# A change to a kernel

A Trainium2 kernel in raw Bass. Each change is traced through the code before it is run; then its result is given, and at the end why.

## The inputs

From the reference program:

~~~python
D_MODEL = 1024
BATCH = 1
SEQ = 512
DEPTH = 2
CHUNK = 64
Q_BLOCK = 128
N_MIXERS = 2
DIFF_HEADS = 8
DIFF_HEAD_DIM = D_MODEL // (2 * DIFF_HEADS)
SB_HEADS = 16
SB_HEAD_DIM = D_MODEL // SB_HEADS
N_GROUPS = 4
EXPERTS_PER_GROUP = 8
N_EXPERTS = N_GROUPS * EXPERTS_PER_GROUP
TOP_K = 2
EXPERT_HIDDEN = D_MODEL // 2
MOE_BLOCK = 128
RMS_EPS = 1e-6
SUBLN_EPS = 1e-5
MEM_LEN = 256
EPS = 1e-6
GLA_HEADS = 4
GLA_DV = 96
GLA_DK = 48
GLA_QK = GLA_HEADS * GLA_DK
GLA_WIDTH = GLA_HEADS * GLA_DV
GLA_GATE_RANK = 16
GLA_TAU = 16.0
GLA_CHUNK = 64
CONV_WIDTH = 256
CONV_K = 3
MLA_HEADS = 6
MLA_NOPE = 64
MLA_ROPE = 32
MLA_V = 64
MLA_Q_RANK = 256
MLA_KV_RANK = 256
MLA_WIDTH = MLA_HEADS * MLA_V
ROPE_BASE = 10000.0
D_MIX = GLA_WIDTH + CONV_WIDTH + MLA_WIDTH
MEM_HEADS = 4
MEM_HEAD_DIM = 128
MEM_INNER = MEM_HEADS * MEM_HEAD_DIM
IN_WIDTH = sum(IN_SPLITS)
_drawn_inputs = setup_inputs
def setup_inputs(seed=0):
    out = dict(first_inputs(seed))
    for name, value in second_inputs(seed + 1).items():
        if name != "x":
            out[name + "_2"] = value
    return out
def setup_inputs(seed=0):
    import zlib
    import numpy as np
    out = dict(_drawn_inputs(seed))
    spreads = {}
    factors = {'norm1_g': 3.373,
     'diff_lambda_k1': 8.0,
     'diff_lambda_q2': 8.0,
     'diff_subln_g': 3.934,
     'router_group_b': 5.185,
     'router_expert_b': 3.932,
     'gla_b_gate_2': 8.0,
     'gla_norm_2': 5.772,
     'mla_q_norm_2': 8.0,
     'mla_kv_norm_2': 8.0,
     'norm_xattn_2': 8.0,
     'norm_mem_2': 8.0,
     'norm_final_2': 2.826}
    for name, (base, spread) in spreads.items():
        noise = np.random.default_rng([zlib.crc32(name.encode()), seed]).standard_normal(out[name].shape)
        drawn = base * np.exp(spread * noise) if base else spread * noise
        out[name] = __import__('jax').numpy.asarray(drawn.astype(out[name].dtype))
    for name, factor in factors.items():
        out[name] = (out[name] * factor).astype(out[name].dtype)
    return out
~~~

## The kernel

This version passes the check below. Parts that the changes do not touch are left out, as marked.

~~~python
import math
from contextlib import ExitStack
import numpy as np
import concourse.bass as bass
from concourse import mybir
F32 = mybir.dt.float32
F32R = mybir.dt.float32r
I32 = mybir.dt.int32
ALU = mybir.AluOpType
ACT = mybir.ActivationFunctionType
AX = mybir.AxisListType.X
P = 128
D = 1024
S = 512
T = S // P
KD = D // P
DEPTH = 2
BANK = 512
BANKS = 8
SLOTS = 4
SLOT = 4096
NEG = -1e30
BIG = float(1 << 20)
DIFF_HEADS = 8
DIFF_LAMBDA_INIT = 0.8 - 0.6 * math.exp(0.0)
SB_HEADS = 16
# ... lines 27 to 34 left out
MAX_BLOCKS = EXPERTS + MORE_BLOCKS
MIN_PAIRS = EXPERTS // 2
MAX_PAIRS = MAX_BLOCKS // 2
TABLE = MAX_BLOCKS + 4
MEM = 256
MT = MEM // P
GH, GDK, GDV, CHUNK = 4, 48, 96, 64
GQK, GV = GH * GDK, GH * GDV
CW = 256
# ... lines 44 to 46 left out
XH, XD = 4, 128
# ... lines 48 to 86 left out
    at, n = {}, 0
    for name, a in parts.items():
        at[name] = (n, a.shape[1])
# ... lines 90 to 94 left out
        self.kind, self.arg, self.fill, self.load, self.turn, self.residual = kind, arg, fill, load, turn, residual
        self.scaled, self.grouped, self.tiles_before = scaled, grouped, tiles_before
        self.updates = updates
def attention_steps(heads, ahead, per_head):
    steps = heads * T
# ... lines 100 to 117 left out
def diff_fills():
    numbered = [what_s for what_s in diff_order() if what_s[0] != "mod_rest"]
    return {what_s: n for n, what_s in enumerate(numbered)}
def project_fills():
    at, fills = 0, {}
# ... lines 123 to 137 left out
def gla_fill(stage, what, h, part=0):
# ... lines 139 to 157 left out
N_LATE = 2 + 4 + 9
def plan_stages():
    kinds = []
    for layer in range(DEPTH):
        kinds += [("mod", layer), ("norm", ("first1", layer)), ("qkv", layer),
# ... lines 163 to 180 stand in the diff
    }
    readers = {
# ... lines 183 to 189 stand in the diff
        plan.append(Stage(kind, arg, fill, len(last_reader), seen.get(kind, 0), residual,
                          scaled, grouped, tiles, updates))
# ... lines 192 to 201 stand in the diff
        for r in readers.get(kind, []):
            last_reader += [fill + r] * (2 if (kind, arg) in UNITS else 1)
        if kind in ("attn_out", "mix_out", "x_out"):
            residual = ("fills", fill)
        if kind in ("combine", "final"):
# ... lines 207 to 210 left out
def build_program(nc, x, c, norm1_g, norm2_g, ada_w, ada_b, diff_w_in, diff_w_out,
# ... lines 212 to 219 left out
    plan, last_reader = plan_stages()
    ctx = ExitStack()
    with ctx:
        def sbuf(name, shape, dtype=F32):
            return ctx.enter_context(nc.sbuf_tensor(name, shape, dtype))
        def semaphore(name):
            return ctx.enter_context(nc.semaphore(name))
# ... lines 227 to 230 left out
        XN, XN_R = twofold("normed_by_token", [P, T, D])
        HT, HT_R = twofold("normed_by_feature", [P, KD, S])
        BIGA, BIGA_R = twofold("projections", [P, T * 3136])
        RING, RING_R = twofold("weight_ring", [P, SLOTS, SLOT])
        X = sbuf("residual", [P, T, D])
        GB = sbuf("gates", [P, 2, D])
        SCR, SCR_R = twofold("scratch", [P, 6144])
        CON = sbuf("constants", [P, TABLE_WIDTH])
        COLS = sbuf("columns", [P, 4, KD])
        GCOL = sbuf("gain_columns", [P, 10, KD])
# ... lines 241 to 248 left out
        ident = const("ident")
        ones = const("ones")
        SUMSQ = sbuf("sum_of_squares", [P, 32])
        RSTD = sbuf("reciprocal_rms", [P, 32])
        QUERY_SCALE = RSTD[:, 16:16 + T]
        MX = sbuf("row_max", [P, 4, 2])
        SUM = sbuf("row_sum", [P, 4, 2])
# ... lines 256 to 258 left out
        SUBG = sbuf("subln_gain", [P, 2])
# ... lines 260 to 263 left out
        WTS = sbuf("expert_weights", [P, 2, T])
# ... lines 265 to 277 left out
        at = table_at["alibi"][0]
        CWT = CON[:, at:at + 3 * CW].rearrange("p (j n) -> p j n", j=3)
        RG = sbuf("rank_gains", [P, 2, 2])
# ... lines 281 to 286 stand in the diff
        inputs_in = semaphore("inputs_in")
        dve_done = semaphore("dve_done")
        act_done = semaphore("act_done")
        pool_done = semaphore("pool_done")
        def full_wait(eng, n):
            eng.wait_ge(bank_full[n % BANKS], n // BANKS + 1)
        def drained_wait(eng, n):
            eng.wait_ge(bank_drained[n % BANKS], n // BANKS + 1)
        def free_wait(eng, n):
            if n >= BANKS:
                eng.wait_ge(bank_drained[n % BANKS], n // BANKS)
        def loaded_wait(eng, u):
            eng.wait_ge(slot_loaded[u % SLOTS], 16 * (u // SLOTS + 1))
        def bank(n):
            return PS[:, n % BANKS, :]
        def slot(u, width, k=KD):
            return RING[:, u % SLOTS, 0:k * width].rearrange("p (k n) -> p k n", k=k)
        def residual_wait(eng, stage, t=None):
            if stage.residual is None:
                return
            how, n = stage.residual
            tiles = range(T) if t is None else [t]
            if how == "updates":
                eng.wait_ge(residual_written, n - T + 1 + tiles[-1])
            else:
                for tile in tiles:
                    drained_wait(eng, n + 2 * tile)
                    drained_wait(eng, n + 2 * tile + 1)
# ... lines 315 to 317 left out
        sumsq_ready = semaphore("sumsq_ready")
        rstd_ready = semaphore("rstd_ready")
        xn_ready = semaphore("xn_ready")
# ... lines 321 to 333 left out
        negmax_ready = semaphore("negmax_ready")
        diff_exp = semaphore("diff_exp")
# ... lines 336 to 344 left out
        o_full = semaphore("o_full")
# ... lines 346 to 353 left out
# ... lines 354 to 359 stand in the diff
# ... lines 360 to 375 left out
        late_inputs_in = semaphore("late_inputs_in")
        stored = semaphore("stored")
        PARTS = 6
        class Blocks:
            def __init__(self, layer):
# ... lines 381 to 397 left out
# ... lines 398 to 411 stand in the diff
        xn_halves = xn_d.rearrange("s (h n) -> (s h) n", h=2)
        y_halves = y_d.rearrange("s (h n) -> (s h) n", h=2)
        MOD_ROW = [SCR[:, 4096 + BANK * n:4096 + BANK * (n + 1)] for n in range(2)]
# ... lines 415 to 427 stand in the diff
            return SCR[:, 3072 + BANK * (s % 2):3072 + BANK * (s % 2 + 1)]
# ... lines 429 to 441 left out
        LATENT_AT = 8
# ... lines 443 to 458 left out
        GATES = ((C_GGATE, GV), (C_CGATE, CW), (C_MGATE, MH * MV))
# ... lines 460 to 473 left out
        at = 0
# ... lines 475 to 494 left out
        def RT(name):
            return ROUTE[name]
        def gains(stage):
            which, layer = stage.arg
            if which == "first1":
# ... lines 500 to 507 stand in the diff
                h, j = divmod(k, KD // 2)
                return slice(BANK * h + j, BANK * (h + 1), KD // 2)
# ... lines 510 to 520 left out
        STICK_AT = [0, 512, 1024, 896]
# ... lines 522 to 533 left out
        def by_row(w, n0, n1):
            return w[:, n0:n1].rearrange("(p k) n -> p k n", p=P)
# ... lines 536 to 540 left out
        def whole_loads(stage):
# ... lines 542 to 552 left out
            if stage.kind == "latent_up":
                return [(MH * MQ, 2, by_row(mla_w_uq_2[layer], 0, MH * MQ)),
                        (MH * (NOPE + MV), 2, by_row(mla_w_ukv_2[layer], 0, MH * (NOPE + MV)))]
            if stage.kind == "mix_out":
# ... lines 557 to 564 stand in the diff
        HT_HIGH = SCR_R[:, 0:KD * S].rearrange("p (k s) -> p k s", k=KD)
        HT_LOW = HT_R.rearrange("p (k s) -> p k s", k=KD)
        def unit_width(stage, i):
            return BANK
# ... lines 569 to 575 stand in the diff
        def _(sp):
            def bias_row(g):
                layer, cols = mod_group(g)
                sp.dma_start(MOD_BIAS, ada_b[layer:layer + 1, cols]).then_inc(bias_row_in, 16)
# ... lines 580 to 592 left out
            def stage_of(kind, layer):
                return next(stage for stage in plan if (stage.kind, stage.arg) == (kind, layer))
            for stage in plan:
# ... lines 596 to 650 left out
                for n, load in enumerate(weight_loads(stage)):
# ... lines 652 to 671 left out
                    sp.dma_start(slot(u, width, k), src).then_inc(slot_loaded[u % SLOTS], 16)
                if stage.kind == "diff":
                    for g in (1, 2):
                        group_stored(sp, g)
# ... lines 676 to 684 stand in the diff
# ... lines 685 to 692 left out
                    for n in range(2 * PARTS):
                        if n < 2 * SLOTS and n % 2 == 0:
# ... lines 695 to 702 stand in the diff
                    sp.wait_ge(blocks_ready, layer + 1)
                    later_pairs = sp.value_load(CTRL[0:1, MAX_BLOCKS + 1:MAX_BLOCKS + 2], min_val=MIN_PAIRS - 1, max_val=MAX_PAIRS - 1)
                    with sp.Fori(0, later_pairs) as b:
                        for i in range(2):
                            e = sp.value_load(CTRL[0:1, bass.ds(2 * b + (i + 3), 1)], min_val=0, max_val=EXPERTS - 1)
# ... lines 708 to 714 stand in the diff
                last.then_inc(bank_full[n % BANKS], 1)
            pe.wait_ge(inputs_in, 16 * N_FIRST)
            for stage in plan:
                f0, u0, layer = stage.fill, stage.load, stage.arg
# ... lines 719 to 767 left out
                if stage.kind == "qkv":
                    for j in range(24):
                        if j % 4 == 0:
                            w_high, w_low = unit_ready(j // 4)
                        cols = slice((j % 4) * P, (j % 4 + 1) * P)
                        if j < 16:
                            split_fill(f0 + j, bank(f0 + j), lambda k: (w_high[:, k, cols], w_low[:, k, cols]),
                                       lambda k: (HT_HIGH[:, k, :], HT_LOW[:, k, :]))
# ... lines 776 to 787 stand in the diff
                        n = f0 + j
# ... lines 789 to 805 stand in the diff
                        drained_wait(pe, n)
# ... lines 807 to 917 left out
                if stage.kind == "route":
# ... lines 919 to 929 left out
                    for t in range(T):
                        for j in range(t + 1):
                            pe.matmul(bank(f0 + 1)[:, t * EXPERTS:(t + 1) * EXPERTS], const("before") if j == t else ones, a[:, j, :], start=j == 0, stop=j == t)
# ... lines 933 to 943 stand in the diff
# ... lines 944 to 952 left out
                    with pe.Fori(0, n_pairs) as b:
                        for i in range(2):
# ... lines 955 to 973 left out
                            for h in range(2):
                                w = PART_AT[PARTS * i + 4 + h].rearrange("p (k n) -> p k n", k=2)
                                pe.wait_ge(s.loaded[PARTS * i + 4 + h], 16 * b + 16)
                                for j in range(2):
                                    for half in range(2):
# ... lines 979 to 985 stand in the diff
                        w_high, w_low = unit_ready(j)
                        for t in range(T):
                            n, cols = made["chunk", j, t], slice(t * P, (t + 1) * P)
# ... lines 989 to 1025 left out
                if stage.kind in ("latent", "xattn"):
                    order, heads, _, span, dv, _ = soft_plan(stage)
# ... lines 1028 to 1033 stand in the diff
                    for (what, s), n in made.items():
                        h, i = divmod(s, T)
                        free_wait(pe, n)
                        if what in ("turn_q", "turn_k"):
                            src = QM if what == "turn_q" else KM
# ... lines 1039 to 1141 left out
        def _(act):
# ... lines 1143 to 1147 left out
            def drained(instruction, n):
                instruction.then_inc(bank_drained[n % BANKS], 1)
# ... lines 1150 to 1174 left out
            act.activation(CCOL[:, 1, :], CCOL[:, 0, :], ACT.Exp, scale=-1.0).then_inc(act_prepared, 1)
            for stage in plan:
                f0, layer = stage.fill, stage.arg
                if stage.kind == "qkv" and layer == 0:
# ... lines 1179 to 1196 stand in the diff
                        for t in range(T):
                            act.wait_ge(xn_ready, stage.tiles_before + t + 1)
# ... lines 1199 to 1204 stand in the diff
                        n = f0 + k
                        if k % 2 == 0:
                            full_wait(act, n)
                            bias = 0.0 if shift is None else shift[:, k:k + 1]
                            drained(act.activation(HT[:, k, 0:tiles * P], bank(n)[:, 0:tiles * P], ACT.Identity, bias=bias, scale=gain[:, k:k + 1]), n)
# ... lines 1210 to 1214 left out
                if stage.kind == "qkv":
                    for j in range(8):
# ... lines 1217 to 1219 left out
# ... lines 1220 to 1225 stand in the diff
                            unit_high(stage, 5 + j // T)
                        full_wait(act, n)
                        drained(act.copy(V[:, j % T, (j // T) * BANK:(j // T + 1) * BANK], bank(n)), n)
# ... lines 1229 to 1280 left out
                if stage.kind in ("otrans", "mtrans", "xtrans"):
                    for c in range(XH if stage.kind == "xtrans" else KD):
# ... lines 1283 to 1287 left out
                        if product_after(stage):
                            drained_wait(act, n)
                            act.copy(HT_HIGH[:, c, :], HT[:, c, :]).then_inc(chunk_high, 1)
                if stage.kind == "route":
                    act.wait_ge(group_shift, layer + 1)
# ... lines 1293 to 1298 stand in the diff
                    n_pairs = act.value_load(CTRL[0:1, 0:1], min_val=MIN_PAIRS, max_val=MAX_PAIRS)
                    act.sem_inc(s.y_out, 1)
                    with act.Fori(0, n_pairs) as b:
                        for i in range(2):
                            act.wait_ge(s.used, 2 * PARTS * b + (PARTS * i + 2))
                            act.activation(GE, PS[:, 1, 0:HIDDEN // 2], ACT.Exp, scale=-1.0).then_inc(s.gate_exp, 1)
                            act.wait_ge(s.hidden_turned, 2 * b + (i + 1))
                            act.copy(HIDT.rearrange("p j h s -> p (j h s)"), PS[:, 3, 0:2 * P]).then_inc(s.hidden_ready, 1)
# ... lines 1307 to 1323 stand in the diff
                            n = made["chunk", j, t]
                            full_wait(act, n)
                            if j == t == 0:
                                act.wait_ge(rstd_ready, stage.scaled)
                            drained(act.activation(PR[:, t, at:at + width], bank(n), ACT.Identity, scale=RSTD[:, t:t + 1]), n)
# ... lines 1329 to 1422 left out
        def _(pool):
# ... lines 1424 to 1428 left out
            def rstd(n, width, eps, ready, at=0):
                settle(pool.tensor_scalar(RSTD[:, at:at + n], SUMSQ[:, at:at + n], 1.0 / width, eps, ALU.mult, ALU.add))
                pool.tensor_tensor(RSTD[:, at:at + n], RSTD[:, at:at + n], const("minus_half")[:, 0:n], ALU.pow).then_inc(ready, 1)
# ... lines 1432 to 1445 left out
            def store_group(g):
                layer, cols = mod_group(g)
                pool.dma_start(mod_d[layer, cols].rearrange("(j n) -> j n", j=MOD_CHUNKS), MOD_ROW[g % 2][0:P:32, :]).then_inc(mod_stored[g % 2], 16)
# ... lines 1449 to 1454 stand in the diff
                        rstd(T, D, 1e-6, pool_done)
                        own[0] += 1
                        pool.wait_ge(pool_done, own[0])
                        pool.tensor_scalar(QUERY_SCALE, RSTD[:, 0:T], XD ** -0.5, None, ALU.mult).then_inc(rstd_ready, 1)
# ... lines 1459 to 1537 left out
        def _(dve):
# ... lines 1539 to 1543 left out
            def drained(instruction, n):
                instruction.then_inc(bank_drained[n % BANKS], 1)
# ... lines 1546 to 1560 left out
            for stage in plan:
# ... lines 1562 to 1611 left out
                if stage.kind == "qkv":
                    unit_low_half(stage, 1)
                    unit_low_half(stage, 2)
                    for j in range(8):
                        if j % T == 0:
                            unit_low_half(stage, 3 + j // T)
# ... lines 1618 to 1623 stand in the diff
                        drained(dve.tensor_copy(V[:, j % T, (j // T) * BANK:(j // T + 1) * BANK], bank(n)), n)
                if stage.kind == "diff":
                    made = {what_s: f0 + n for what_s, n in diff_fills().items()}
                    steps = DIFF_HEADS * T
# ... lines 1628 to 1705 left out
                if stage.kind in ("attn_out", "mix_out", "x_out"):
                    if stage.kind == "attn_out":
                        dve.wait_ge(mod_gates_in, 32 * (layer + 1))
                    for t in range(T):
                        for half in range(2):
                            n = f0 + 2 * t + half
                            cols = slice(half * BANK, (half + 1) * BANK)
                            full_wait(dve, n)
                            if stage.kind == "attn_out":
# ... lines 1715 to 1720 stand in the diff
# ... lines 1721 to 1784 left out
                            dve.tensor_scalar(RT("places")[:, 2 * t + j, :].rearrange("p (h s) -> p h s", h=2), const("iota").unsqueeze(1).to_broadcast([P, 2, ROWS]),
                                              RT("places_of")[:, j, t:t + 1], None, ALU.is_equal)
                            last = dve.tensor_scalar(RT("blocks")[:, 2 * t + j, :], const("iota")[:, 0:TABLE], RT("blocks_of")[:, j, t:t + 1],
                                                     const("row_id")[:, 2 * t + j:2 * t + j + 1], ALU.is_equal, ALU.mult)
# ... lines 1789 to 1797 left out
                    settle(dve.tensor_scalar_add(pairs, pairs, ROUNDER))
# ... lines 1799 to 1809 stand in the diff
                    dve.scalar_tensor_tensor(TABI[:, 0, :], RT("source"), 2.0, half, ALU.mult, ALU.add)
                    dve.scalar_tensor_tensor(TABI[:, 1, :], RT("target"), 2.0, half, ALU.mult, ALU.add).then_inc(blocks_ready, 1)
                if stage.kind == "experts":
# ... lines 1813 to 1822 left out
                    with dve.Fori(0, n_pairs) as b:
                        for i in range(2):
# ... lines 1825 to 1832 left out
                            dve.tensor_tensor(HID, GR, PS[:, 2, 0:HIDDEN // 2], ALU.mult).then_inc(s.hidden, 1)
                            dve.wait_ge(s.rows_turned, 2 * b + (i + 2))
# ... lines 1835 to 1846 stand in the diff
                def rotate(dst1, dst2, x1, x2, cos, sin, tmp):
# ... lines 1848 to 1851 left out
                    return dve.tensor_tensor(dst2, tmp[2], tmp[3], ALU.add)
# ... lines 1853 to 1858 stand in the diff
                            n = made["chunk", j, t]
                            full_wait(dve, n)
                            if (j, t) == (0, 1):
                                dve.wait_ge(rstd_ready, stage.scaled)
# ... lines 1863 to 1900 left out
                if stage.kind == "latent_up":
# ... lines 1902 to 1916 left out
                    dve.drain().then_inc(mixer_up, 1)
                if stage.kind == "xq":
# ... lines 1919 to 1932 stand in the diff
                    steps = heads * T
                    def turned_k(r):
                        if stage.kind == "latent" and r % T == 0 and r < steps:
                            nk = made["turn_k", r]
                            full_wait(dve, nk)
# ... lines 1938 to 1943 stand in the diff
                            L, n = span(r % T), made["scores", r]
# ... lines 1945 to 2059 left out
~~~

## The check

Each version is built for the chip and then run in the instruction-level simulator with its race detector on. The run must end, and the outputs must be finite and agree with the reference within bounds. A version can fail by a data race, a semaphore race, a deadlock, NaN or inf, wrong values, a read of memory that it has not written, or a refusal by the build. The simulator fills memory that was never written with NaN and refuses most reads of bytes that still belong to an earlier tile.

## Change 1, to the kernel above

~~~diff
--- before.py
+++ after.py
@@ -163,18 +163,18 @@
                   ("diff" if layer == 0 else "stick", layer)]
         if layer == 0:
             kinds += [("otrans", 0)]
-        kinds += [("attn_out", layer), ("norm", ("first2", layer)), ("route", layer), ("experts", layer),
-                  ("combine", layer)]
+        kinds += [("memory", layer), ("attn_out", layer), ("norm", ("first2", layer)), ("route", layer),
+                  ("experts", layer), ("xkv", layer), ("combine", layer)]
     kinds += [("final", 0)]
     for layer in range(DEPTH):
         kinds += [("norm", ("mix", layer)), ("project", layer), ("latent_up", layer), ("latent", layer),
                   ("gla", layer), ("conv", layer), ("mtrans", layer), ("mix_out", layer),
-                  ("norm", ("xattn", layer)), ("xq", layer), ("norm", ("mem", layer)), ("xkv", layer),
+                  ("norm", ("xattn", layer)), ("xq", layer),
                   ("xattn", layer), ("xtrans", layer), ("x_out", layer)]
     kinds += [("final", 1)]
     fills = {
         "mod": 1, "norm": KD, "qkv": 24, "diff": len(diff_fills()), "stick": 0, "otrans": KD,
-        "attn_out": 8, "route": 3, "experts": 0, "combine": 0, "final": 0,
+        "attn_out": 8, "memory": 0, "route": 3 + KD // 2, "experts": 0, "combine": 0, "final": 0,
         "project": len(project_fills()), "latent_up": 4 * T, "latent": MH * (2 + 3 * T),
         "gla": 8 + GH * 6, "conv": 2, "mtrans": KD, "mix_out": 8,
         "xq": XH, "xkv": XH + MT, "xattn": 3 * XH * T, "xtrans": XH, "x_out": 8,
@@ -183,7 +183,7 @@
         "diff": [diff_fills()["mod", g] for g in range(1, MOD_GROUPS) for _ in range(MOD_CHUNKS)], "attn_out": [6, 7],
         "qkv": [T * j + T - 1 for j in range(3 * D // BANK)],
         "project": [project_fills()["chunk", j, T - 1] for j in range(len(IN_CHUNKS))], "latent_up": [2 * T - 1, 4 * T - 1],
-        "mix_out": [6, 7], "xq": [XH - 1], "xkv": [XH - 1, XH + MT - 1], "x_out": [7],
+        "mix_out": [6, 7], "xq": [XH - 1], "x_out": [7],
     }
     plan, last_reader, fill, seen, residual, updates, scaled, grouped, tiles = [], [], 0, {}, None, 0, 0, 0, 0
     for kind, arg in kinds:
@@ -192,10 +192,12 @@
         plan[-1].units = UNITS.get((kind, arg), 0)
         plan[-1].units_before = sum(stage.units for stage in plan[:-1])
         plan[-1].splits_before = KD * sum(stage.units > 0 for stage in plan[:-1])
-        scaled += kind in ("norm", "final")
+        scaled += kind in ("norm", "memory", "final")
         grouped += kind in ("otrans", "latent_up", "gla")
         if kind == "norm" and arg[0] not in UNSCALED:
-            tiles += MT if arg[0] == "mem" else T
+            tiles += T
+        if kind == "memory":
+            tiles += MT
         seen[kind] = seen.get(kind, 0) + 1
         if (kind, arg) == ("mod", 1):
             continue
@@ -281,6 +283,7 @@
         xn_d = nc.dram_tensor("xn_rows", [S, D], F32, kind="Internal").ap()
         mod_d = nc.dram_tensor("modulation", [DEPTH, 6 * D], F32, kind="Internal").ap()
         y_d = nc.dram_tensor("y_rows", [2 * S, D], F32, kind="Internal").ap()
+        memory_d = nc.dram_tensor("memory_keys_values", [DEPTH, P, XH * MEM + MT * XH * XD], F32, kind="Internal").ap()
         bank_full = [semaphore(f"bank_full{n}") for n in range(BANKS)]
         bank_drained = [semaphore(f"bank_drained{n}") for n in range(BANKS)]
         slot_loaded = [semaphore(f"slot_loaded{n}") for n in range(SLOTS)]
@@ -354,6 +357,9 @@
         blocks_ready = semaphore("blocks_ready")
         xn_stored = semaphore("xn_stored")
         experts_over = semaphore("experts_over")
+        expert_banks_over = semaphore("expert_banks_over")
+        memory_in = semaphore("memory_in")
+        memory_stored = semaphore("memory_stored")
         rows_back = [semaphore(f"rows_back{t}") for t in range(T)]
         weighted = semaphore("weighted")
         gain_in = semaphore("gain_in")
@@ -398,14 +404,14 @@
                 self.hidden_ready = s("hidden_ready")
                 self.y_out = s("y_out")
         blocks = [Blocks(layer) for layer in range(DEPTH)]
-        XG = BIGA[:, 0:512]
-        XGT = BIGA[:, 512:1024].rearrange("p (j h s) -> p j h s", j=4, h=2)
-        HID = BIGA[:, 1024:1280]
-        HIDT = BIGA[:, 1280:1536].rearrange("p (j h s) -> p j h s", j=2, h=2)
-        YB = BIGA[:, 1536:2048]
-        GE = BIGA[:, 2048:2304]
-        GR = BIGA[:, 2304:2560]
-        Y2 = BIGA[:, 0:8192].rearrange("p (j t n) -> p j t n", j=2, t=T)
+        XG = SCR[:, 0:512]
+        XGT = SCR[:, 512:1024].rearrange("p (j h s) -> p j h s", j=4, h=2)
+        HID = SCR[:, 1024:1280]
+        HIDT = SCR[:, 1280:1536].rearrange("p (j h s) -> p j h s", j=2, h=2)
+        YB = SCR[:, 1536:2048]
+        GE = SCR[:, 2048:2304]
+        GR = SCR[:, 2304:2560]
+        Y2 = [XN, HT.rearrange("p (t a) n -> p t (a n)", t=T)]
         PART = SLOT // 2
         PART_AT = [RING[:, n // 2, PART * (n % 2):PART * (n % 2 + 1)] for n in range(2 * SLOTS)]
         PART_AT += [buf.rearrange("p a n -> p (a n)")[:, PART * n:PART * (n + 1)] for buf in (HT, XN) for n in range(2)]
@@ -415,13 +421,20 @@
         MOD_BIAS = GB[0:1].rearrange("p a n -> p (a n)")
         MOD_WIDTH = MOD_CHUNKS * BANK
         FIRST_ADA = [buf[:, n:n + SLOT].rearrange("p (k n) -> p k n", k=2) for buf, n in ((BIGA, 0), (BIGA, SLOT), (BIGA, 2 * SLOT), (SCR, 0))]
-        MEMT = BIGA[:, 4096:6144].rearrange("p (t n) -> p t n", t=MT)
+        MEM_W = [BIGA[:, SLOT * n:SLOT * (n + 1)].rearrange("p (k n) -> p k n", k=KD) for n in range(2)]
+        MEMT = BIGA[:, 8192:10240].rearrange("p (t n) -> p t n", t=MT)
+        MEM_OUT = BIGA[:, 8192:10240]
+        MEM_K = MEM_OUT[:, 0:XH * MEM].rearrange("p (h s) -> p h s", h=XH)
+        MEM_V = MEM_OUT[:, XH * MEM:].rearrange("p (t n) -> p t n", t=MT)
+        MEMHT = BIGA[:, 10240:12288].rearrange("p (k s) -> p k s", k=KD)
+        MEM_AT = 24
         QM = SCR[:, 0:2304].rearrange("p (t h n) -> p t h n", t=T, h=MH)
         KM = SCR[:, 2304:4608].rearrange("p (t h n) -> p t h n", t=T, h=MH)
         VM = SCR[:, 4608:6144].rearrange("p (t h n) -> p t h n", t=T, h=MH)
         XQT = BIGA[:, 0:2048].rearrange("p (h s) -> p h s", h=XH)
         XKT = BIGA[:, 2048:3072].rearrange("p (h s) -> p h s", h=XH)
         XV = BIGA[:, 3072:4096].rearrange("p (t n) -> p t n", t=MT)
+        XKV = BIGA[:, 2048:4096]
         def SA(s):
             return SCR[:, 1024 * (s % 3):1024 * (s % 3 + 1)].rearrange("p (m n) -> p m n", m=2)
         def AT(s):
@@ -500,8 +513,6 @@
                 return X, T, COLS[:, 1, :], COLS[:, 0, :]
             if which == "first2":
                 return X, T, COLS[:, 3, :], COLS[:, 2, :]
-            if which == "mem":
-                return MEMT, MT, GCOL[:, 8 + layer, :], None
             return X, T, GCOL[:, {"mix": 4, "xattn": 6}[which] + layer, :], None
         def lane_columns(stage, k):
             if stage.arg[0] == "first2":
@@ -557,8 +568,6 @@
                 return [(BANK, KD, by_chunk(w_out_2[layer], n * BANK, (n + 1) * BANK)) for n in range(2)]
             if stage.kind == "xq":
                 return [(BANK, KD, by_row(mem_wq_2[layer], 0, BANK))]
-            if stage.kind == "xkv":
-                return [(BANK, KD, by_row(mem_wk_2[layer], 0, BANK)), (BANK, KD, by_row(mem_wv_2[layer], 0, BANK))]
             if stage.kind == "x_out":
                 return [(D, XH, by_chunk(mem_wo_2[layer], 0, D))]
             return []
@@ -569,7 +578,7 @@
         def rounded_slot(u, width):
             return RING_R[:, (u % SLOTS) * SLOT:(u % SLOTS) * SLOT + KD * width].rearrange("p (k n) -> p k n", k=KD)
         def product_after(stage, steps=1):
-            after = plan[plan.index(stage) + steps]
+            after = [p for p in plan[plan.index(stage):] if p.kind != "memory"][steps]
             return after if after.units else None
         block = ctx.enter_context(nc.Block())
         @block.sync
@@ -676,9 +685,18 @@
                     modulation_columns(0, ((2, 3), (3, 4)))
                     sp.wait_ge(mod_read, (MOD_CHUNKS - 1) * (MOD_GROUPS - 2) + 1)
                     modulation_gates(0)
+                if stage.kind == "attn_out":
+                    if layer == 0:
+                        full_wait(sp, stage_of("diff", 0).fill + len(diff_fills()) - 1)
+                    else:
+                        sp.wait_ge(o_full, SB_HEADS)
+                    sp.dma_start(MEMT, mem_2[0].rearrange("(t p) n -> p t n", p=P)).then_inc(memory_in, 16)
+                    for n, w in enumerate((mem_wk_2, mem_wv_2)):
+                        sp.dma_start(MEM_W[n], by_row(w[layer], 0, BANK)).then_inc(memory_in, 16)
                 if stage.kind == "xq":
                     sp.wait_ge(mixed, 3 * (stage.turn + 1))
-                    sp.dma_start(MEMT, mem_2[0].rearrange("(t p) n -> p t n", p=P)).then_inc(late_inputs_in, 16)
+                    sp.wait_ge(memory_stored, 16 * (layer + 1))
+                    sp.dma_start(XKV, memory_d[layer]).then_inc(late_inputs_in, 16)
                 if stage.kind == "experts":
                     s = blocks[layer]
                     def expert_parts(e):
@@ -695,8 +713,8 @@
                             u = next(u for u in range(stage.load - SLOTS, stage.load) if u % SLOTS == n // 2)
                             full_wait(sp, last_reader[u])
                         if n == 2 * SLOTS:
-                            full_wait(sp, stage.fill - 3)
-                            drained_wait(sp, stage.fill - 3)
+                            full_wait(sp, stage_of("route", layer).fill)
+                            drained_wait(sp, stage_of("route", layer).fill)
                         if n == 2 * SLOTS + 2:
                             sp.wait_ge(xn_stored, 16 * T * (layer + 1))
                         sp.dma_start(part_at(n, 4 if n % PARTS < 4 else 2), expert_parts(n // PARTS)[n % PARTS]).then_inc(s.loaded[n], 16)
@@ -708,7 +726,7 @@
                             for n, src in enumerate(expert_parts(e)):
                                 sp.wait_ge(s.used, 2 * PARTS * b + (PARTS * i + n + 1))
                                 sp.dma_start(part_at(PARTS * i + n, 4 if n < 4 else 2), src).then_inc(s.loaded[PARTS * i + n], 16)
-                    sp.wait_ge(experts_over, 3 * (layer + 1))
+                    sp.wait_ge(expert_banks_over, 2 * (layer + 1))
         @block.tensor
         def _(pe):
             def fill_done(last, n):
@@ -776,12 +794,7 @@
                         else:
                             split_fill(f0 + j, bank(f0 + j), lambda k: (HT_HIGH[:, k, cols], HT_LOW[:, k, cols]),
                                        lambda k: (w_high[:, k, :], w_low[:, k, :]))
-                if stage.kind in ("xq", "xkv"):
-                    norm_fill = f0 - KD
-                    if stage.kind == "xq":
-                        cols, v_tiles = S, 0
-                    else:
-                        cols, v_tiles = MEM, MT
+                if stage.kind == "xq":
                     w = slot(u0, BANK)
                     loaded_wait(pe, u0)
                     for j in range(XH):
@@ -789,17 +802,25 @@
                         free_wait(pe, n)
                         for k in range(KD):
                             if j == 0:
-                                drained_wait(pe, norm_fill + k)
-                            last = pe.matmul(bank(n)[:, 0:cols], w[:, k, j * P:(j + 1) * P], HT[:, k, 0:cols], start=k == 0, stop=k == KD - 1)
+                                drained_wait(pe, f0 - KD + k)
+                            last = pe.matmul(bank(n), w[:, k, j * P:(j + 1) * P], HT[:, k, :], start=k == 0, stop=k == KD - 1)
                         fill_done(last, n)
-                    for t in range(v_tiles):
-                        n = f0 + XH + t
-                        if t == 0:
-                            loaded_wait(pe, u0 + 1)
-                            w = slot(u0 + 1, BANK)
+                if stage.kind == "xkv":
+                    turned_at = f0 - 1 - KD // 2
+                    pe.wait_ge(memory_in, 48 * (layer + 1))
+                    for j in range(XH):
+                        n = f0 + j
                         free_wait(pe, n)
                         for k in range(KD):
-                            last = pe.matmul(bank(n), HT[:, k, t * P:(t + 1) * P], w[:, k, :], start=k == 0, stop=k == KD - 1)
+                            if j == 0 and k % 2 == 0:
+                                drained_wait(pe, turned_at + k // 2)
+                            last = pe.matmul(bank(n)[:, 0:MEM], MEM_W[0][:, k, j * P:(j + 1) * P], MEMHT[:, k, :], start=k == 0, stop=k == KD - 1)
+                        fill_done(last, n)
+                    for t in range(MT):
+                        n = f0 + XH + t
+                        free_wait(pe, n)
+                        for k in range(KD):
+                            last = pe.matmul(bank(n), MEMHT[:, k, t * P:(t + 1) * P], MEM_W[1][:, k, :], start=k == 0, stop=k == KD - 1)
                         fill_done(last, n)
                 if stage.kind == "diff":
                     for n in range(f0 - BANKS, f0):
@@ -933,11 +954,21 @@
                     for t in range(T):
                         last = pe.matmul(bank(f0 + 1)[:, T * EXPERTS:(T + 1) * EXPERTS], ones, a[:, t, :], start=t == 0, stop=t == T - 1)
                     fill_done(last, f0 + 1)
-                    free_wait(pe, f0 + 2)
+                    pe.wait_ge(xn_ready, stage.tiles_before - T)
+                    for m in range(KD // 2):
+                        n = f0 + 2 + m
+                        free_wait(pe, n)
+                        for k in (2 * m, 2 * m + 1):
+                            for t in range(MT):
+                                at = MEM * (k % 2) + t * P
+                                last = pe.transpose(bank(n)[:, at:at + P], MEMT[:, t, k:D:KD], ident)
+                        fill_done(last, n)
+                    f_slots = f0 + 2 + KD // 2
+                    free_wait(pe, f_slots)
                     pe.wait_ge(one_hots, layer + 1)
                     for j in range(2 * T):
-                        last = pe.matmul(bank(f0 + 2)[:, 0:TABLE], RT("places")[:, j, :], RT("blocks")[:, j, :], start=j == 0, stop=j == 2 * T - 1)
-                    fill_done(last, f0 + 2)
+                        last = pe.matmul(bank(f_slots)[:, 0:TABLE], RT("places")[:, j, :], RT("blocks")[:, j, :], start=j == 0, stop=j == 2 * T - 1)
+                    fill_done(last, f_slots)
                 if stage.kind == "experts":
                     s = blocks[layer]
                     def rows_by_feature():
@@ -979,7 +1010,7 @@
                                         last = pe.matmul(PS[ROWS * half:ROWS * (half + 1), 4, :], HIDT[:, j, h, :], w[:, j, BANK * half:BANK * (half + 1)],
                                                          start=h == 0 and j == 0, stop=h == 1 and j == 1, skip_group_check=True)
                                 last.then_inc(s.used, 1)
-                    pe.wait_ge(experts_over, 3 * (layer + 1))
+                    pe.wait_ge(expert_banks_over, 2 * (layer + 1))
                 if stage.kind == "project":
                     made = {what: f0 + n for what, n in project_fills().items()}
                     for j in range(len(IN_CHUNKS)):
@@ -1028,6 +1059,8 @@
                     latent = stage.kind == "latent"
                     for n in range(f0 - BANKS, f0):
                         drained_wait(pe, n)
+                    if not latent:
+                        pe.wait_ge(late_inputs_in, 16 * (N_LATE + layer + 1))
                     if latent:
                         pe.wait_ge(mixer_up, 2 * (stage.turn + 1))
                     made = {what_s: n for n, what_s in enumerate(order, f0)}
@@ -1179,18 +1212,29 @@
                     act.wait_ge(dve_prepared, 3)
                     act.activation(LAM[:, 2:4], LAM[:, 0:2], ACT.Exp).then_inc(act_prepared, 1)
                 def squares(stage):
-                    src, tiles = (X, T) if stage.kind == "final" else gains(stage)[0:2]
-                    if src is not X:
-                        act.wait_ge(rstd_ready, stage.scaled)
-                        act.wait_ge(late_inputs_in, 16 * (N_LATE + stage.arg[1] + 1))
-                        full_wait(act, f0 - XH - 1)
-                    for t in range(tiles):
-                        if src is X:
-                            residual_wait(act, stage, t)
-                        last = act.activation(XN[:, t, :], src[:, t, :], ACT.Square, accum_out=SUMSQ[:, t:t + 1])
+                    for t in range(T):
+                        residual_wait(act, stage, t)
+                        last = act.activation(XN[:, t, :], X[:, t, :], ACT.Square, accum_out=SUMSQ[:, t:t + 1])
+                    last.then_inc(sumsq_ready, 1)
+                def memory_out():
+                    before = [p for p in plan[:plan.index(stage)] if p.kind == "xkv"][-1]
+                    for t in range(MT):
+                        n = before.fill + XH + t
+                        full_wait(act, n)
+                        drained(act.copy(MEM_V[:, t, :], bank(n)), n)
+                    for n in range(before.fill, before.fill + XH + MT):
+                        drained_wait(act, n)
+                    act.dma_start(memory_d[before.arg], MEM_OUT).then_inc(memory_stored, 16)
+                if stage.kind == "memory":
+                    act.wait_ge(memory_in, 48 * (layer + 1))
+                    for t in range(MT):
+                        last = act.activation(MEMHT[:, 4 * t:4 * t + 4, :].rearrange("p k s -> p (k s)"), MEMT[:, t, :], ACT.Square,
+                                              accum_out=SUMSQ[:, MEM_AT + t:MEM_AT + t + 1])
                     last.then_inc(sumsq_ready, 1)
                 if stage.kind == "final" or stage.kind == "norm" and stage.arg[0] not in UNSCALED:
                     squares(stage)
+                if stage.kind == "final" and layer == 0:
+                    memory_out()
                 if stage.kind == "norm":
                     _, tiles, gain, shift = gains(stage)
                     if stage.arg[0] == "first2":
@@ -1199,6 +1243,8 @@
                             act.dma_start(xn_d[t * P:(t + 1) * P, :], XN[:, t, :]).then_inc(xn_stored, 16)
                     if product_after(stage):
                         unit_high(product_after(stage), 0)
+                    if stage.arg == ("first1", 1):
+                        memory_out()
                     if stage.arg == ("first1", 0):
                         act.wait_ge(dve_prepared, 2)
                     for k in range(KD):
@@ -1220,6 +1266,8 @@
                         drained(act.mul(QT[:, j, :], bank(f0 + j), HD ** -0.5), f0 + j)
                     unit_high(stage, 3)
                     unit_high(stage, 4)
+                    if layer:
+                        act.wait_ge(memory_stored, 16)
                     for j in range(0, 8, 2):
                         n = f0 + 16 + j
                         if j % T == 0:
@@ -1293,6 +1341,13 @@
                     act.activation(RT("gexp"), RT("gshift"), ACT.Exp).then_inc(group_exp, 1)
                     act.wait_ge(pair_diff, layer + 1)
                     act.activation(RT("gapexp"), RT("gap"), ACT.Exp).then_inc(pair_exp, 1)
+                    act.wait_ge(late_inputs_in, 16 * N_LATE)
+                    for m in range(KD // 2):
+                        n = f0 + 2 + m
+                        full_wait(act, n)
+                        for k in (2 * m, 2 * m + 1):
+                            last = act.activation(MEMHT[:, k, :], bank(n)[:, MEM * (k % 2):MEM * (k % 2 + 1)], ACT.Identity, scale=GCOL[:, 8 + layer, k:k + 1])
+                        drained(last, n)
                 if stage.kind == "experts":
                     s = blocks[layer]
                     act.wait_ge(blocks_ready, layer + 1)
@@ -1307,17 +1362,23 @@
                             act.wait_ge(s.used, 2 * PARTS * b + (PARTS * i + 6))
                             act.wait_ge(s.y_free, 2 * b + (i + 1))
                             act.copy(YB, PS[:, 4, :]).then_inc(s.y_out, 1)
-                    act.drain().then_inc(experts_over, 1)
+                    act.drain().then_inc(expert_banks_over, 1)
                 if stage.kind == "combine":
-                    act.wait_ge(experts_over, 3 * (layer + 1))
+                    act.wait_ge(expert_banks_over, 2 * (layer + 1))
+                    act.wait_ge(experts_over, layer + 1)
                     for t in range(T):
                         for j in range(2):
-                            act.dma_start(Y2[:, j, t, :], y_d[j * S + t * P:j * S + (t + 1) * P, :]).then_inc(rows_back[t], 16)
+                            act.dma_start(Y2[j][:, t, :], y_d[j * S + t * P:j * S + (t + 1) * P, :]).then_inc(rows_back[t], 16)
                     for t in range(T):
                         act.wait_ge(rows_back[t], 32 * (layer + 1))
-                        act.mul(Y2[:, 0, t, :], Y2[:, 0, t, :], WTS[:, 0, t:t + 1]).then_inc(weighted, 1)
+                        act.mul(Y2[0][:, t, :], Y2[0][:, t, :], WTS[:, 0, t:t + 1]).then_inc(weighted, 1)
+                    before = plan[plan.index(stage) - 1]
+                    for j in range(XH):
+                        full_wait(act, before.fill + j)
+                        drained(act.copy(MEM_K[:, j, :], bank(before.fill + j)[:, 0:MEM]), before.fill + j)
                 if stage.kind == "project":
                     made = {what: f0 + n for what, n in project_fills().items()}
+                    act.wait_ge(memory_stored, 16 * DEPTH)
                     for j, (at, width) in enumerate(IN_CHUNKS):
                         unit_high(stage, j + 1)
                         for t in range(0, T, 2):
@@ -1449,6 +1510,9 @@
             pool.wait_ge(inputs_in, 16 * N_FIRST)
             for stage in plan:
                 layer = stage.arg
+                if stage.kind == "memory":
+                    pool.wait_ge(sumsq_ready, stage.scaled + 1)
+                    rstd(MT, D, 1e-6, rstd_ready, MEM_AT)
                 if stage.kind in ("norm", "final"):
                     pool.wait_ge(sumsq_ready, stage.scaled + 1)
                     if stage.kind == "norm" and stage.arg[0] == "xattn":
@@ -1618,6 +1682,8 @@
                         full_wait(dve, f0 + 8 + j)
                         drained(dve.tensor_copy(KT[:, j, :], bank(f0 + 8 + j)), f0 + 8 + j)
                     unit_low_half(stage, 5)
+                    if layer:
+                        dve.wait_ge(memory_stored, 16)
                     for j in range(1, 8, 2):
                         n = f0 + 16 + j
                         full_wait(dve, n)
@@ -1715,6 +1781,10 @@
                                 gated_y = SCR[:, 5120 + half * BANK:5120 + (half + 1) * BANK]
                                 settle(dve.tensor_tensor(gated_y, bank(n), GB[:, 0, cols], ALU.mult))
                                 drained(dve.tensor_tensor(X[:, t, cols], X[:, t, cols], gated_y, ALU.add), n)
+                                if (t, half) == (1, 1):
+                                    dve.wait_ge(rstd_ready, stage.scaled)
+                                    for m in range(MT):
+                                        dve.tensor_scalar(MEMT[:, m, :], MEMT[:, m, :], RSTD[:, MEM_AT + m:MEM_AT + m + 1], None, ALU.mult).then_inc(xn_ready, 1)
                             else:
                                 drained(dve.tensor_tensor(X[:, t, cols], X[:, t, cols], bank(n), ALU.add), n)
                 if stage.kind == "route":
@@ -1799,11 +1869,12 @@
                     settle(dve.tensor_scalar_add(pairs, pairs, -ROUNDER))
                     dve.tensor_scalar_add(CTRL[0:1, MAX_BLOCKS + 1:MAX_BLOCKS + 2], pairs, -1.0)
                     settle(dve.tensor_copy(CTRL[0:1, 0:1], pairs))
-                    full_wait(dve, f0 + 2)
-                    raw = bank(f0 + 2)[:, 0:TABLE]
+                    f_slots = f0 + 2 + KD // 2
+                    full_wait(dve, f_slots)
+                    raw = bank(f_slots)[:, 0:TABLE]
                     settle(dve.tensor_scalar(RT("empty"), raw, 0.0, BIG, ALU.is_equal, ALU.mult))
-                    drained(dve.scalar_tensor_tensor(RT("target"), raw, -1.0, RT("empty"), ALU.add, ALU.add), f0 + 2)
-                    drained_wait(dve, f0 + 2)
+                    drained(dve.scalar_tensor_tensor(RT("target"), raw, -1.0, RT("empty"), ALU.add, ALU.add), f_slots)
+                    drained_wait(dve, f_slots)
                     settle(dve.tensor_scalar(RT("source"), RT("target"), S - 0.5, -float(S), ALU.is_gt, ALU.mult))
                     settle(dve.tensor_tensor(RT("source"), RT("source"), RT("target"), ALU.add))
                     half = const("second_half").to_broadcast([P, TABLE])
@@ -1835,12 +1906,12 @@
                             dve.tensor_tensor(XGT, turned, gains_at, ALU.mult).then_inc(s.rows_scaled, 1)
                             dve.wait_ge(s.rows_scaled, 2 * b + (i + 2))
                             dve.tensor_tensor(XGT, XGT, shifts_at, ALU.add).then_inc(s.rows_ready, 1)
-                    dve.drain().then_inc(experts_over, 1)
+                    dve.drain().then_inc(expert_banks_over, 1)
                 if stage.kind == "combine":
                     for t in range(T):
                         dve.wait_ge(rows_back[t], 32 * (layer + 1))
                         dve.wait_ge(weighted, T * layer + t + 1)
-                        y1, y2 = Y2[:, 0, t, :], Y2[:, 1, t, :]
+                        y1, y2 = Y2[0][:, t, :], Y2[1][:, t, :]
                         settle(dve.scalar_tensor_tensor(y1, y2, WTS[:, 1, t:t + 1], y1, ALU.mult, ALU.add))
                         settle(dve.tensor_tensor(y1, y1, GB[:, 1, :], ALU.mult))
                         dve.tensor_tensor(X[:, t, :], X[:, t, :], y1, ALU.add).then_inc(residual_written, 1)
@@ -1853,6 +1924,7 @@
                 half = ROPE // 2
                 if stage.kind == "project":
                     made = {what: f0 + n for what, n in project_fills().items()}
+                    dve.wait_ge(memory_stored, 16 * DEPTH)
                     for j, (at, width) in enumerate(IN_CHUNKS):
                         unit_low_half(stage, j + 1)
                         for t in range(1, T, 2):
@@ -1919,14 +1991,6 @@
                     for h in range(XH):
                         full_wait(dve, f0 + h)
                         drained(dve.tensor_copy(XQT[:, h, :], bank(f0 + h)), f0 + h)
-                if stage.kind == "xkv":
-                    for h in range(XH):
-                        full_wait(dve, f0 + h)
-                        drained(dve.tensor_copy(XKT[:, h, :], bank(f0 + h)[:, 0:MEM]), f0 + h)
-                    for t in range(MT):
-                        n = f0 + XH + t
-                        full_wait(dve, n)
-                        drained(dve.tensor_copy(XV[:, t, :], bank(n)), n)
                 if stage.kind in ("latent", "xattn"):
                     order, heads, scale, span, dv, o_at = soft_plan(stage)
                     made = {what_s: n for n, what_s in enumerate(order, f0)}
@@ -1938,6 +2002,8 @@
                             if r >= 2 * T:
                                 full_wait(dve, made["scores", r - T - 1])
                             drained(dve.tensor_copy(LKT(r // T)[0:MQ, :], bank(nk)[0:MQ, :]), nk)
+                    if stage.kind == "xattn":
+                        dve.wait_ge(rstd_ready, stage.scaled)
                     turned_k(0)
                     for r in range(steps + AHEAD + 1):
                         if r < steps:
~~~

### Trace

1. The diff in order.
   - Plan: a "memory" stage goes before attn_out, xkv goes between experts and combine, and route grows to 3 + 4 = 7 fills. xkv leaves `readers`; `scaled` and `tiles` now count memory.
   - New DRAM `memory_d`; new semaphores `expert_banks_over`, `memory_in`, `memory_stored`.
   - Expert scratch XG..GR moves from BIGA to SCR 0:2560. Y2 moves from BIGA to XN and HT.
   - BIGA now holds MEM_W 0:8192, MEMT and MEM_OUT 8192:10240, MEMHT 10240:12288. XKV is 2048:4096.
   - SP loads memory and its weights at attn_out and reloads XKV at xq.
   - PE: transposes in route, products in xkv. ACT: squares, MEMHT, MEM_K, MEM_V, a store. Pool: a second rstd. DVE: scaling of MEMT.
   - Waits on `memory_stored` go into qkv (layer 1) and project.

2. Fill numbers. Let route start at R. Its fills are R, R+1, transposes R+2..R+5, and `f_slots = f0 + 2 + KD // 2` = R+6. Experts add 0, so xkv starts at R+7. `turned_at = f0 - 1 - KD // 2` = R+7-5 = R+2, so k=0 waits for R+2 and k=6 for R+5. SP's old `stage.fill - 3` was R; `stage_of("route", layer).fill` is R. The counts agree.

3. Is each fill drained once? R+2..R+5 are drained by ACT in route, R+6 by DVE. The four K fills of xkv are drained in combine, where `plan[plan.index(stage) - 1]` is xkv. Its two V fills are drained in `memory_out`. That runs once per layer: at first1 of layer 1 and at final 0. The next norm's PE `free_wait` reuses those banks only after these drains, and ACT reaches them before its own k loop. V depends only on earlier work, so no cycle forms.

4. Is BIGA free when SP loads it? Layer 0 waits `full_wait` on the last diff fill, layer 1 waits `o_full >= SB_HEADS`. The Trainium skill states that matmuls complete in program order, so the last diff fill covers PE's earlier reads of projections. The increments of `o_full` and other engines' uses of BIGA are left out. Three DMAs give 48; both readers wait 48*(layer+1), the full count, which the skill requires.

5. Statistics. ACT squares after `memory_in`, with MEMHT as dump, into SUMSQ 24:26. Pool waits `sumsq_ready >= scaled + 1`, then writes RSTD 24:26 and increments `rstd_ready`. QUERY_SCALE is RSTD 16:20, so no overlap. At attn_out `stage.scaled` includes memory, so DVE's wait is met by exactly that increment. The settle between pool's two operations orders its read.

6. Can DVE's wait at `(t, half) == (1, 1)` hang? It needs pool, ACT's memory stage and SP's loads. SP needs the end of attention, not attn_out's drains. ACT's memory stage comes before attn_out. PE can fill at most eight banks meanwhile. No arrow returns to DVE's later drains.

7. MEMT in place: ACT's reads end before `sumsq_ready`, then rstd, then DVE. Two `xn_ready` increments follow. Route's `stage.tiles_before - T` removes the first2 tiles, leaving the count through memory, if first2 counts as scaled, as its ACT wait on `stage.tiles_before + t + 1` suggests. First2's statistics need the last attn_out drains, issued by DVE after the memory scaling, so its increments cannot come early.

8. Layout. `MEMT[:, t, k:D:KD]` puts feature p*8+k at partition p; `by_row` weights use `(p k)`. GCOL column k matches. Two k of 256 columns fill 512 fp32, one bank. The four transposes per bank do not accumulate, so shared clearing is harmless. ACT overwrites the squares' dump before PE reads MEMHT under the drains.

9. ACT's `late_inputs_in >= 16 * N_LATE` in layer 0 route: the lines issuing those inputs are left out, so whether they are already issued cannot be checked. XKV's later increments come after `mixed`, hence after this wait in layer 0.

10. PE writes absolute banks 0 to 4 in experts. Could it overwrite R+2..R+5 under ACT? The lines opening that stage are left out, so its entry drain waits cannot be read. ACT's own experts work comes after its route drains. On leaving, both PSUM readers drain: ACT and DVE give 2 per layer, and pool, which the skill says cannot touch PSUM, is rightly outside that count. PE's last writes to banks are all consumed by ACT or DVE.

11. SCR at 0:2560: HT_HIGH there is read by attn_out on PE. The blocks follow `blocks_ready`, which follows `f_slots`, later in PE order. Pool's scatter from YB is covered by `experts_over >= layer + 1` before combine, assuming pool was the third contributor of the old 3; its line is left out. ROUTE's location is also left out; gathers into XG come after the tables' last printed reads.

12. Y2 in XN and HT: both held expert weights. ACT's last `s.used` wait covers part 6 of the final block, so PE has read them. Then squares write XN only after `residual_wait` on `residual_written`, whose DVE instruction is the last reader of y1. HT is written after PE's fills, which need the finished residual. XN rows were stored before weights landed, by `xn_stored`.

13. MEM_OUT store: K and V drains are waited on, then the ACT DMA. Layer 1 QT and KT cover MEM_W only, read by PE before qkv's fills. V covers 8192:12288; ACT and DVE wait `memory_stored >= 16` before it. Project waits 32. The second store is issued only after layer 1, so 16 has one meaning.

14. XKV: SP waits `mixed` and `memory_stored`, then writes 2048 columns, K 1024 then V 1024, matching XKT and XV. PE waits for 16*(N_LATE+layer+1). The removed mem norm carried an ordering for QUERY_SCALE; `dve.wait_ge(rstd_ready, stage.scaled)` in xattn replaces it.

15. Removed loads: xkv's two slots leave both `weight_loads` and `readers`, so ring indices stay paired. `product_after` skips memory, so otrans still finds attn_out.

16. No printed line gives a failure. The riskiest access is the overlay of MEMT, MEMHT and MEM_OUT on V, which the `memory_in` and `memory_stored` waits close. Residual doubt sits at the unseen experts entry and at the late inputs. The forecast is a pass.

Verdict before the run: it passes the check (chance of passing: 74 in 100).

### Result

The version passed the check. It also gave the right result on a Trainium2 chip.

## Why change 1 passed

A near version failed with a data race:

~~~text
RaceCondition: Single-core race (core 0)
READ(reciprocal_rms) without proper synchronization with prior op WRITE(reciprocal_rms) which is Pool instruction #630, but this READ is only synchronized with Pool instructions through #627.
Prior Instruction I-10486 :  PL TensorScalarPtr wait:S[pool_done]>=55 out=[dt.float32@reciprocal_rms_set+16:[[32, 128], [1, 4]]] in=[dt.float32@reciprocal_rms_set:[[32, 128], [1, 4]], 0.08838834764831845] op0=AluOpType.mult reverse0=False op1=AluOpType.bypass reverse1=False apply_transpose=False is_tensor_scalar_addr=False is_scalar_tensor_tensor=False is_tensor_tensor_scan=False negate_second_output=False  update:S[rstd_ready]++1
[cut]
~~~

From that version to this one:

~~~diff
--- before.py
+++ after.py
@@ -2003,4 +2003,6 @@
                                 full_wait(dve, made["scores", r - T - 1])
                             drained(dve.tensor_copy(LKT(r // T)[0:MQ, :], bank(nk)[0:MQ, :]), nk)
+                    if stage.kind == "xattn":
+                        dve.wait_ge(rstd_ready, stage.scaled)
                     turned_k(0)
                     for r in range(steps + AHEAD + 1):
~~~

The place most easily broken was `QUERY_SCALE`, which is `RSTD[:, 16:16 + T]`. Pool writes it in the xattn norm with `pool.tensor_scalar(QUERY_SCALE, ...).then_inc(rstd_ready, 1)`.

In the kernel before the change, the "mem" norm carried the ordering. ACT's `squares` ran `act.wait_ge(rstd_ready, stage.scaled)` before the memory squares, and the xkv products followed through PE. DVE's `full_wait` on the xkv banks therefore came after Pool's write. The change moves that norm away and removes ACT's wait and DVE's xkv block, so the chain is gone.

The new `dve.wait_ge(rstd_ready, stage.scaled)` replaces it. `scaled` rises once for each norm, memory and final stage, so at xattn it includes the increment on the `QUERY_SCALE` write.

The near version lacks only this wait. Its message names the write: Pool #630, output at offset 16 with four columns, updating `rstd_ready`; the read was ordered only through #627. The reader is cut off; likely it is DVE's use of the scale in xattn.

The deciding rule comes from the message: a read needs synchronization with the last write of its bytes. The Trainium skill agrees that engines synchronize only through semaphores.

The trace in hindsight. Step 14 decided it: it names the lost `QUERY_SCALE` ordering and the wait that replaces it. 

Step 16 ranked the MEMT, MEMHT and MEM_OUT overlay as riskiest; the near run puts a demonstrated failure at step 14's wait instead.

Several steps rest on left-out lines. Step 10's "absolute banks 0 to 4" has only banks 1 to 4 in print, and the experts entry is unseen. Step 11 assumes Pool's part in `experts_over` and ROUTE's place. Step 13 assumes where QT, KT and V lie in BIGA. Step 9 leaves the late inputs open.

The simulator pass settles these doubts for the simulated run, and the right result on the chip is separate evidence for the run there.

To carry over. When a stage is moved earlier, list the waits that leave with it and check each value that still crosses engines afterwards, such as a scale written by Pool, for a wait that covers its last write.
